# A change to a kernel

A Trainium2 kernel in raw Bass for eight cores. Each change is traced through the code before it is run; then its result is given, and at the end why.

## The reference

~~~python
import jax, jax.numpy as jnp
from jax import lax
import numpy as np
D_MODEL = 1024
BATCH = 8
SEQ = 2048
DEPTH = 1
DEC_BATCH = 128
DEC_SEQ = 1
PAST_LEN = 16384
PAGE_SIZE = 128
N_META = 16
POOL_WINDOWS = (2, 4, 8, 16)
N_POOL_GROUPS = len(POOL_WINDOWS)
POOL_WIDTH = D_MODEL // 2
POOL_GC = POOL_WIDTH // N_POOL_GROUPS
POOL_OUT_GC = D_MODEL // N_POOL_GROUPS
POOL_BUF = max(POOL_WINDOWS) - 1
CONV_WIDTH = D_MODEL // 2
CONV_W = 3
D_FF = 2816
EPS = 1e-6
IN_SIZES = (POOL_WIDTH, CONV_WIDTH, CONV_WIDTH, CONV_WIDTH, D_MODEL, D_MODEL)
IN_SPLITS = tuple(int(s) for s in np.cumsum(IN_SIZES)[:-1])
IN_TOTAL = int(sum(IN_SIZES))
kernel_name = "pool_shortconv_gated_hybrid_step"
def rmsnorm(x, g):
    xf = x.astype(jnp.float32)
    y = xf * lax.rsqrt(jnp.mean(xf * xf, axis=-1, keepdims=True) + EPS)
    return (y * g.astype(jnp.float32)).astype(x.dtype)
def causal_dwconv(x, buf, w):
    T = x.shape[1]
    xp = jnp.concatenate([buf.astype(x.dtype), x], axis=1)
    y = xp[:, 0:T] * w[0]
    for k in range(1, CONV_W):
        y = y + xp[:, k:k + T] * w[k]
    return y, xp[:, T:]
def multiscale_pool(u, buf, pos0, w_pool, scale):
    B, T, _ = u.shape
    up = jnp.concatenate([buf.astype(u.dtype), u], axis=1)
    cs = jnp.cumsum(up.astype(jnp.float32), axis=1)
    cs = jnp.pad(cs, ((0, 0), (1, 0), (0, 0)))
    hi = cs[:, POOL_BUF + 1:POOL_BUF + 1 + T]
    pos = (pos0 + jnp.arange(T)).astype(jnp.int32)
    uf = u.astype(jnp.float32)
    outs = []
    for g, w in enumerate(POOL_WINDOWS):
        sl = slice(g * POOL_GC, (g + 1) * POOL_GC)
        lo = cs[:, POOL_BUF + 1 - w:POOL_BUF + 1 - w + T, sl]
        cnt = jnp.minimum(w, pos + 1).astype(jnp.float32)[None, :, None]
        outs.append((hi[..., sl] - lo) / cnt - uf[..., sl])
    pooled = jnp.stack(outs, axis=2).astype(u.dtype)
    mixed = jnp.einsum('btgc,gco->btgo', pooled, w_pool).reshape(B, T, D_MODEL)
    return mixed * scale, up[:, T:]
def trunk_layer(x, pos0, buf_pool, buf_conv, buf_ffn, w_in, w_pool, pool_scale, w_conv,
                w_conv_out, w_o, w_up, w_ffn_conv, w_down, g_pre_mix, g_post_mix,
                g_pre_ffn, g_post_ffn):
    h = rmsnorm(x, g_pre_mix)
    z = h @ w_in
    u, v, bg, cg, ga, gb = jnp.split(z, IN_SPLITS, axis=-1)
    a, new_pool = multiscale_pool(u, buf_pool, pos0, w_pool, pool_scale)
    cv, new_conv = causal_dwconv(cg * v, buf_conv, w_conv)
    b = (bg * cv) @ w_conv_out
    merged = jax.nn.sigmoid(ga) * a + jax.nn.sigmoid(gb) * b
    x = x + rmsnorm(merged @ w_o, g_post_mix)
    h = rmsnorm(x, g_pre_ffn)
    upc, new_ffn = causal_dwconv(h @ w_up, buf_ffn, w_ffn_conv)
    gate, val = jnp.split(upc, 2, axis=-1)
    y = (jax.nn.silu(gate) * val) @ w_down
    x = x + rmsnorm(y, g_post_ffn)
    return x, new_pool, new_conv, new_ffn
def setup_inputs(seed: int = 0) -> dict:
    key = jax.random.key(seed)
    ks = jax.random.split(key, 20)
    f32 = jnp.float32
    nrm = lambda k, shape, s: jax.random.normal(k, shape, f32) * s
    return {
        "x_prompt": nrm(ks[0], (BATCH, SEQ, D_MODEL), 1.0),
        "x_sample": nrm(ks[1], (DEC_BATCH, DEC_SEQ, D_MODEL), 1.0),
        "state_pool": nrm(ks[2], (DEPTH, DEC_BATCH, POOL_BUF, POOL_WIDTH), 1.0),
        "state_conv": nrm(ks[3], (DEPTH, DEC_BATCH, CONV_W - 1, CONV_WIDTH), 1.0),
        "state_ffn": nrm(ks[4], (DEPTH, DEC_BATCH, CONV_W - 1, 2 * D_FF), 1.0),
        "meta_tokens": nrm(ks[5], (N_META, D_MODEL), 1.0),
        "w_in": nrm(ks[6], (DEPTH, D_MODEL, IN_TOTAL), D_MODEL ** -0.5),
        "w_pool": nrm(ks[7], (DEPTH, N_POOL_GROUPS, POOL_GC, POOL_OUT_GC), POOL_GC ** -0.5),
        "pool_scale": 1.0 + nrm(ks[8], (DEPTH, D_MODEL), 0.05),
        "w_conv": nrm(ks[9], (DEPTH, CONV_W, CONV_WIDTH), CONV_W ** -0.5),
        "w_conv_out": nrm(ks[10], (DEPTH, CONV_WIDTH, D_MODEL), CONV_WIDTH ** -0.5),
        "w_o": nrm(ks[11], (DEPTH, D_MODEL, D_MODEL), D_MODEL ** -0.5),
        "w_up": nrm(ks[12], (DEPTH, D_MODEL, 2 * D_FF), D_MODEL ** -0.5),
        "w_ffn_conv": nrm(ks[13], (DEPTH, CONV_W, 2 * D_FF), CONV_W ** -0.5),
        "w_down": nrm(ks[14], (DEPTH, D_FF, D_MODEL), D_FF ** -0.5),
        "g_pre_mix": 1.0 + nrm(ks[15], (DEPTH, D_MODEL), 0.05),
        "g_post_mix": 1.0 + nrm(ks[16], (DEPTH, D_MODEL), 0.05),
        "g_pre_ffn": 1.0 + nrm(ks[17], (DEPTH, D_MODEL), 0.05),
        "g_post_ffn": 1.0 + nrm(ks[18], (DEPTH, D_MODEL), 0.05),
    }
def reference(x_prompt, x_sample, state_pool, state_conv, state_ffn, meta_tokens, w_in, w_pool,
              pool_scale, w_conv, w_conv_out, w_o, w_up, w_ffn_conv, w_down, g_pre_mix,
              g_post_mix, g_pre_ffn, g_post_ffn):
    meta = jnp.broadcast_to(meta_tokens.astype(x_prompt.dtype)[None], (BATCH, N_META, D_MODEL))
    xp = jnp.concatenate([meta, x_prompt], axis=1)
    xs = x_sample
    zp_pool = jnp.zeros((BATCH, POOL_BUF, POOL_WIDTH), xp.dtype)
    zp_conv = jnp.zeros((BATCH, CONV_W - 1, CONV_WIDTH), xp.dtype)
    zp_ffn = jnp.zeros((BATCH, CONV_W - 1, 2 * D_FF), xp.dtype)
    pp, pc, pf, sp, sc, sf = [], [], [], [], [], []
    for l in range(DEPTH):
        params = (w_in[l], w_pool[l], pool_scale[l], w_conv[l], w_conv_out[l], w_o[l], w_up[l],
                  w_ffn_conv[l], w_down[l], g_pre_mix[l], g_post_mix[l], g_pre_ffn[l],
                  g_post_ffn[l])
        xp, np_, nc_, nf_ = trunk_layer(xp, 0, zp_pool, zp_conv, zp_ffn, *params)
        pp.append(np_); pc.append(nc_); pf.append(nf_)
        xs, ns_p, ns_c, ns_f = trunk_layer(xs, PAST_LEN, state_pool[l], state_conv[l],
                                           state_ffn[l], *params)
        sp.append(ns_p); sc.append(ns_c); sf.append(ns_f)
    y_prompt = xp[:, N_META:]
    y_sample = xs
    return (y_prompt, y_sample, jnp.stack(pp), jnp.stack(pc), jnp.stack(pf),
            jnp.stack(sp), jnp.stack(sc), jnp.stack(sf))
~~~

## The kernel

This version passes the check below. Parts that the changes do not touch are left out, as marked.

~~~python
import numpy as np
import concourse.bass as bass
import concourse.mybir as mybir
from concourse.bass_utils import run_bass_kernel_spmd
F32 = mybir.dt.float32
BF16 = mybir.dt.bfloat16
AF = mybir.ActivationFunctionType
ALU = mybir.AluOpType
AX = mybir.AxisListType
NCORES = 8
NS = 16
D = 1024
KC = 8
DFF = 2816
FC = 22
EPS = 1e-6
WINS = (2, 4, 8, 16)
NTOK = 2080
TA = (512, 392, 392, 392, 392)
OA = (0, 512, 904, 1296, 1688)
NTA = 5
NMX = 512
NA = 392
SCA = NA - NS
TB_N = (448, 464, 448, 448, 256)
OB = (0, 448, 912, 1360, 1808)
NTB = 5
NB = 464
FH = FC // 2
HW = FH * 128
JORD = [j for i in range(FH) for j in (i, FH + i)]
NBL = TB_N[-1]
# ... lines 33 to 39 stand in the diff
C_WF = 52
C_IC = 184
C_EPS = 248
FSEQ = (("v", 0), ("c", 0), ("v", 1), ("c", 1), ("u", 0), ("v", 2), ("c", 2), ("b", 0),
        ("b", 1), ("v", 3), ("c", 3), ("b", 2), ("u", 1), ("b", 3), ("u", 2), ("u", 3))
NRAW = (7, 7)
M0, M1 = 9, 12
# ... lines 47 to 51 left out
class _Op:
    __slots__ = ("idx", "eng", "fn", "dma", "deps", "sig", "sem", "val", "dur", "byts", "pri",
                 "start", "end", "succ", "nd", "tab", "flt", "off")
class Sched:
# ... lines 56 to 60 left out
    def add(self, eng, fn, r=(), w=(), dma=False, dur=0.0, byts=0, pri=0, tab=None, after=(), flt=False):
# ... lines 62 to 64 left out
        op.pri, op.off = 0.0, pri
        op.sig, op.sem, op.val, op.tab, op.flt = False, None, 0, tab, flt
        raw, oth = set(), set()
        lw, rd = self.last_w, self.readers
        rt, wt = self._tok(r), self._tok(w)
        for t in rt:
            if t in lw:
                raw.add(lw[t])
# ... lines 73 to 83 left out
        deps = set(raw)
# ... lines 85 to 239 left out
    def emit(self, eng, e):
        known = {}
        ops = self.ops
        for op in self.seqs[eng]:
            need = {}
            for d in op.deps:
                dop = ops[d]
                k = id(dop.sem)
                if k not in need or need[k][1] < dop.val:
                    need[k] = (dop.sem, dop.val, dop.end)
# ... lines 250 to 259 left out
def build_nc():
    from contextlib import ExitStack
    nc = bass.Bass("TRN2", target_bir_lowering=False)
    def din(name, shape):
        return nc.dram_tensor(name, list(shape), F32, kind="ExternalInput").ap()
    def dout(name, shape):
        return nc.dram_tensor(name, list(shape), F32, kind="ExternalOutput").ap()
# ... lines 267 to 279 left out
    y_last = dout("y_last", [NBL, D])
# ... lines 281 to 286 left out
    w_dns = nc.dram_tensor("w_dns", [5, 4, 128, HW], BF16).ap()
    xtok = nc.dram_tensor("xtok", [NBL, D], F32).ap()
# ... lines 289 to 291 left out
    big = stack.enter_context(nc.sbuf_tensor("big", [128, SBW], F32))
    ps = stack.enter_context(nc.psum_tensor("ps", [128, 4096], F32))
    class Buf:
        def __init__(self, off, n, width, bf16=False):
            self.off, self.n, self.width, self.bf16 = off, n, width, bf16
            self.cw = width // 2 if bf16 else width
            assert off % GR == 0 and self.cw % GR == 0, (off, self.cw)
            self.words = n * self.cw
            self.end = off + self.words
            assert self.end <= SBW, self.end
            flat = big[:, off:off + self.words]
            if bf16:
                flat = flat.bitcast(BF16)
            self.flat = flat
            self.ap = flat.rearrange("p (c n) -> p c n", c=n)
        def t(self, c0=0, n=None):
            n = self.n - c0 if n is None else n
            return ("sb", self.off + c0 * self.cw, n * self.cw)
    class Alloc:
        def __init__(self, lo):
            self.o = lo
        def __call__(self, n, width, bf16=False):
            b = Buf(self.o, n, width, bf16)
# ... lines 315 to 317 left out
    CSTB = com(1, 256)
# ... lines 319 to 322 left out
    SD = com(3, NMX)
# ... lines 324 to 330 left out
    def per_tile(n, bf16, offs):
        return [Buf(o, n, TA[t], bf16) for t, o in enumerate(offs)]
    al = Alloc(A0)
    o_merged = al(KC, NMX, True).off
    o_gt = al(4, NMX).off
    o_h1 = al(KC, NA, True).off
    POOLB = al(4, NMX, True)
    BGCVB = al(4, NMX, True)
    o_h0 = al(KC, NMX, True).off
    o_h2s = al(KC, NA, True).off
    UW, PW = NMX + 16, NMX + 8
    U = al(4, UW)
    P = al(4, PW)
    o_cv = al(2, NMX).off
    o_pt = al(2, UW).off
    F_END = al.o
    o_x = al(KC, NMX).off
    o_r = o_cv + 5 * NA + 32 + KC * NA
# ... lines 349 to 357 stand in the diff
    H2S = [XSQ2[0]] + per_tile(KC, True, [o_h2s] * NTA)[1:4] + [XSQ2[4]]
    MERGED = per_tile(KC, True, [o_merged] * NTA)
    RAW = [MERGED[0], Buf(o_gt, KC, NA, True)]
    PS = [(1, 0), (1, 2)] + [(0, None)] * 3
    H = per_tile(KC, True, [o_h1 if t % 2 else o_h0 for t in range(NTA)])
    GT = per_tile(4, False, [o_gt] * NTA)
    POOLED = per_tile(4, True, [POOLB.off, o_h2s] + [POOLB.off] * 3)
    BGCV = per_tile(4, True, [BGCVB.off, POOLED[1].end] + [BGCVB.off] * 3)
    CV = [Buf(o_cv, 2, NMX), Buf(o_r, 3, NA)] + [Buf(o_cv, 3, NA)] * 3
    PT = [Buf(o_pt, 2, UW), Buf(CV[1].end, 2, NA + 16)] + [Buf(CV[2].end, 2, NA + 16)] * 3
    assert PT[2].end <= X[2].off and BGCV[1].end <= U.off and PT[1].end <= R[0].end
    ST_POOL = Buf(o_h2s, 4, 15 * NS)
    class Blocks:
        def __init__(self, offs):
            self.b = [Buf(o, 1, KC * 128, True) for o in offs]
        def ap(self, i):
            return self.b[i].ap[:, 0, :]
        def t(self, i):
            return self.b[i].t()
    BW = KC * 64
    NMID = 12
    NR, NW = 3, 4
    W_UP = Blocks([W0 + BW * i for i in range(16)] + [U.off + BW * i for i in range(NMID)] +
                  [W0 + BW * (16 + i) for i in range(16)])
    assert U.off + BW * NMID <= F_END
    DW = FC * 64
    ring = Alloc(W_POOL.off)
    W_DN = [ring(1, FC * 128, True) for _ in range(4)]
    WQ = {(4, 1): Buf(W0, 4, HW, True), (0, 0): Buf(W0 + 2 * DW, 4, HW, True),
          (4, 0): Buf(W0 + 16 * BW + 1024, 4, HW, True), (0, 1): Buf(W_DN[2].off, 4, HW, True)}
# ... lines 388 to 390 left out
    bl = Alloc(GT[4].end)
    h2a = bl(KC, TB_N[0] + 8, True)
    assert Y.end <= h2a.off and h2a.end <= POOLB.off
    STG = Buf(bl.o, 1, 200)
    assert STG.end <= POOLB.off
    TB.append(bl(2, NB))
    g0 = bl(FC, TB_N[0], True)
    assert h2a.off >= GT[4].end and g0.end <= U.off, (h2a.off, g0.end)
    bl = Alloc(U.off + BW * NMID)
    g1 = bl(FC, NB, True)
# ... lines 401 to 408 stand in the diff
    assert SB5.end <= W_DN[3].end
    bl = Alloc(XSQ2[4].end)
    h2b = bl(KC, NB + 8, True)
    PRE = Buf(h2b.off + 800, 44, NS)
    PREW = Buf(ST_CONV.off - 44 * NS, 44, NS)
    H2, G = [h2a, h2b], [g0, g1]
    ST_FFN = Buf(h2b.off, 44, 2 * NS)
    assert ST_FFN.end <= PREW.off and PRE.end <= h2b.end <= ST_CONV.off
    TAIL = Buf(h2b.off, 1, 44 * 18)
    assert XSQ2[0].end <= ST_CONV.off
    bl = Alloc(U.off)
    X3 = [Buf(W0 + 4 * DW, 4, TB_N[3]), bl(4, TB_N[3])]
    assert X3[0].end <= W0 + 16 * BW
    G4B = bl(1, D)
    XTOK = [bl(1, D), Buf(W0 + 16 * BW, 1, D)]
    YTOK = [bl(1, D), bl(1, D)]
    JUNK = bl(1, 512, True)
    assert bl.o <= U.off + BW * NMID
    ROWS = (0, 4, 1, 5, 2, 6, 3, 7)
    VSUM = {4: ((1, 0), (1, 1), ALU.add), 3: ((0, 0), (0, 1), ALU.add), 2: ((0, 0), (1, 1), ALU.add),
            1: ((0, 1), (1, 1), ALU.subtract), 0: ((0, 0), (1, 0), ALU.subtract)}
    def wdn_load(s):
        m, buf = ROWS[s], W_DN[s % NW]
        wload(buf, w_dn[m:m + 1], 0, after=[last_pe[0]])
    def wdn_store(s):
        m, buf = ROWS[s], W_DN[s % NW]
        sp_dma(w_dnb[m], buf.flat, [buf.t()], [("wdb", m)], 128 * FC * 128 * 2, after=[last_pe[0]])
    st_rr = [0]
    def wsum(m):
        bufs = [W_DN[(2 * m + i) % NW] for i in range(2)]
        for v, ((r0, h0), (r1, h1), op) in VSUM.items():
            for c, (lo, n) in enumerate(((0, HW),) if m < 2 else ((0, 768), (768, HW - 768))):
                o = WST[m // 2][st_rr[0] % len(WST[m // 2])]
                st_rr[0] += 1
                i0, i1 = (bufs[r].flat[:, h * HW + lo:h * HW + lo + n] for r, h in ((r0, h0), (r1, h1)))
                dve(lambda e, o=o, i0=i0, i1=i1, op=op, n=n: e.tensor_tensor(out=o.flat[:, 0:n], in0=i0, in1=i1, op=op),
                    [x.t() for x in (bufs[r0], bufs[r1])], [o.t()], n, rate=2.0, after=[last_pe[0]])
                sp_dma(w_dns[v, m, :, lo:lo + n], o.flat[:, 0:n], [o.t()], [("wds", v, m, c)], 128 * n * 2)
    STEPS = [(p, md) for p in "FGABCDE" for md in range(2)]
    WSRC = {"A": 2, "B": 1, "E": 0, "F": 4, "G": 3}
    QSRC = {"C": (4, 1), "D": (0, 0)}
    RING = [(t, p, md) for t in range(1, NTB - 1) for p, md in STEPS if t < NTB - 2 or p in WSRC]
# ... lines 451 to 459 left out
    def sw_load(s):
        if s >= len(RING):
            return
        _, p, md = RING[s]
        buf = W_DN[s % NR]
        src, dep = w_src(p, md)
        sp_dma(buf.flat.rearrange("p (m c) -> p m c", m=2), src, dep, [buf.t()], 128 * 2 * HW * 2, after=[last_pe[0]])
    def q_load(r0, o, md):
        buf = WQ[(r0, o)]
# ... lines 469 to 472 left out
    def bank(b, n, lo=0):
        return ps[:, b * 512 + lo:b * 512 + n]
    S = Sched()
    bank_rr = [0]
    SB = 7
# ... lines 478 to 481 left out
    KCST = CSTB.t()
    def act(fn, r, w, n, psum=False, ap=0, **k):
        return S.add("act", fn, r, w, dur=n / 1.2 + (170 if psum else 200) + 93 * ap, **k)
    def dve(fn, r, w, n, psum=False, stt=False, rate=1.0, **k):
        S.add("dve", fn, r, w, dur=n / (0.96 * rate) + 155 + (55 if stt else 0), **k)
    def pool_tt(fn, r, w, n, **k):
        S.add("pool", fn, r, w, dur=n * 2.17 + 100, **k)
    last_pe = [None]
# ... lines 490 to 498 left out
    def sp_dma(out, in_, r, w, byts, pri=0, after=()):
        return S.add("sp", lambda e: e.dma_start(out=out, in_=in_), r, w, dma=True, byts=byts, pri=pri, after=after)
    def pool_dma(out, in_, r, w, byts, acc=False, mx=4096, pri=0, after=()):
        if acc:
            return S.add("pool", lambda e: e.dma_start(out=out, in_=in_, accum_op=ALU.add, max_dma_last_dim=mx),
                         r, w, dma=True, byts=byts, pri=pri, after=after)
        return S.add("pool", lambda e: e.dma_start(out=out, in_=in_, max_dma_last_dim=mx), r, w, dma=True,
                     byts=byts, pri=pri, after=after)
    BL = KC * 128
    def wload(buf, src, m, after=()):
        rows, per = buf.n // src.shape[0], src.shape[2]
        return pool_dma(buf.flat[:, m * per:(m + 1) * per], src[m], [], [buf.t(m * rows, rows)], 128 * per * 4, mx=2048,
                        after=after)
    up_next = [0]
    def wup(n):
        i, hi = up_next[0], min(44, up_next[0] + n)
        up_next[0] = hi
        for k in range(i, hi):
            pool_dma(W_UP.ap(k), w_up[k], [], [W_UP.t(k)], 128 * BL * 4, mx=2048, after=[last_pe[0]])
    def load_x(t, parts, after=()):
        st, N = 4 // parts, TA[t]
        return [sp_dma(X[t].flat[:, q * st * 2 * N:(q + 1) * st * 2 * N].rearrange("p (c n) -> p c n", c=st),
                       xT[t][q * st:(q + 1) * st].rearrange("c p n -> p c n"),
                       [], [X[t].t(2 * q * st, 2 * st)], 128 * 2 * st * N * 4, after=after) for q in range(parts)]
    HSB = Buf(ST_CONV.off - 180, 1, 180)
    HS = HSB.ap[:, 0, 0:176].rearrange("p (j h c) -> p j h c", h=2, c=2)
    assert h2b.end <= HSB.off
# ... lines 526 to 529 left out
    def sums(sq, n, lo=0, flt=2500.0):
        pe([(bank(SB, n, lo), ONES, sq.ap[:, r, lo:n]) for r in range(2)], [ONESB.t(), sq.t(0, 2)], [("ps", SB)], n - lo, flt=flt)
    def ln_exp(i, n, sq=None, lo=0, ps_out=False, pri=0, after=()):
        s = SD.ap[:, i, lo:n]
        out, tok = (bank(SB, n, lo), ("ps", SB)) if ps_out else (s, SD.t(i, 1))
        act(lambda e: e.activation(out=s, in_=bank(SB, n, lo), func=AF.Ln, bias=cc(C_EPS)),
            [("ps", SB), "eps"], [SD.t(i, 1)], n, psum=True, ap=1, tab="ln", pri=pri, after=after)
        if sq is None:
            act(lambda e: e.activation(out=out, in_=s, func=AF.Exp, scale=-0.5), [SD.t(i, 1)], [tok], n, tab="ln", pri=pri)
            return
        s2 = SD.ap[:, sq, lo:n]
        act(lambda e: e.activation(out=s2, in_=s, func=AF.Exp, scale=-0.5), [SD.t(i, 1)], [SD.t(sq, 1)], n, tab="ln")
        act(lambda e: e.activation(out=s, in_=s, func=AF.Exp, scale=-1.0), [SD.t(i, 1)], [SD.t(i, 1)], n, tab="ln")
    def rstd(sq, i, sq2, n, lo=0, flt=2500.0):
        tree(sq, n)
        sums(sq, n, lo, flt=flt)
        ln_exp(i, n, lo=lo, sq=sq2)
    def prenorm_sq(t, q):
        sq = H[t]
        N = TA[t]
        act(lambda e: e.activation(out=sq.ap[:, 2 * q:2 * q + 2, 0:N], in_=X[t].ap[:, 2 * q:2 * q + 2, :], func=AF.Square),
            [X[t].t(2 * q, 2)], [sq.t(2 * q, 2)], 2 * N)
    def prenorm(t):
        for q in range(4):
            prenorm_sq(t, q)
        rstd(H[t], *(PS[t] if t > 1 else PS[t][::-1]), TA[t])
        for k in range(KC):
            prenorm_h(t, k)
    def prenorm_h(t, k):
# ... lines 559 to 565 stand in the diff
        N = TA[t]
        wb = W_IN.ap[:, jj, :].rearrange("p (k c) -> p k c", k=KC)
        pe([(bank(b, N, lo), wb[:, k, :], hb.ap[:, k, lo:N]) for k in range(k0, k1)], [W_IN.t(jj, 1), hb.t(k0, k1 - k0)],
           [("ps", b)], N - lo, start=k0 == 0, stop=k1 == KC)
    cv_rr = [0] * NTA
    cv_of = {}
    def conv_c(t, c):
        last = t == NTA - 1
        N, lo = TA[t], lo_of(t, LO)
# ... lines 575 to 581 left out
        act(lambda e: e.activation(out=cv, in_=p[:, 2 + lo:2 + N], func=AF.Copy, scale=cc(C_WC + c)),
            [P.t(c, 1), KCST], [T], N, ap=1)
        for k in (1, 2):
            dve(lambda e, k=k: e.scalar_tensor_tensor(out=cv, in0=p[:, 2 + k + lo:2 + k + N], scalar=cc(C_WC + 4 * k + c),
                                                      in1=cv, op0=ALU.mult, op1=ALU.add),
                [P.t(c, 1), T, KCST], [T], N, stt=True)
        if last:
            cs = cb.ap[:, s, SCA:NA]
            sc = ST_CONV.ap[:, c, :].rearrange("p (r s) -> p r s", r=2)
            dve(lambda e: e.tensor_scalar(out=cs, in0=sc[:, 0, :], scalar1=cc(C_WC + c), scalar2=None, op0=ALU.mult),
                [ST_CONV.t(), KCST, T], [T], NS)
            dve(lambda e: e.scalar_tensor_tensor(out=cs, in0=sc[:, 1, :], scalar=cc(C_WC + 4 + c), in1=cs,
                                                 op0=ALU.mult, op1=ALU.add), [ST_CONV.t(), KCST, T], [T], NS)
            dve(lambda e: e.scalar_tensor_tensor(out=cs, in0=p[:, 4 + SCA:4 + NA], scalar=cc(C_WC + 8 + c), in1=cs,
                                                 op0=ALU.mult, op1=ALU.add), [P.t(c, 1), KCST, T], [T], NS)
        else:
            act(lambda e: e.activation(out=p[:, 2:4], in_=p[:, N + 2:N + 4], func=AF.Copy), [P.t(c, 1)], [P.t(c, 1)], 2)
    def pool_c(t, c):
        last = t == NTA - 1
        N, lo = TA[t], lo_of(t, LO)
# ... lines 602 to 617 left out
        dve(lambda e: e.scalar_tensor_tensor(out=po[:, lo:N], in0=cur[:, 16 + lo:W], scalar=1.0 / w, in1=u[:, 16 + lo:W],
                                             op0=ALU.mult, op1=ALU.subtract), [ct, U.t(c, 1)], [pd.t(c, 1)], N, stt=True)
        tm = RED.ap[:, c, :]
        if t == 0 and w > LO:
            dve(lambda e: e.tensor_tensor(out=tm[:, lo:16], in0=cur[:, 16 + lo:32],
                                          in1=CST[:, C_IC + 16 * c + lo:C_IC + 16 * c + 16],
                                          op=ALU.mult), [ct, KCST], [RED.t(c, 1)], NS)
            dve(lambda e: e.tensor_tensor(out=po[:, lo:16], in0=tm[:, lo:16], in1=u[:, 16 + lo:32], op=ALU.subtract),
                [RED.t(c, 1), U.t(c, 1), pd.t(c, 1)], [pd.t(c, 1)], NS)
        if last:
            dve(lambda e: e.tensor_tensor(out=tm, in0=tm, in1=u[:, 16 + SCA:W], op=ALU.add),
                [RED.t(c, 1), U.t(c, 1)], [RED.t(c, 1)], NS)
            dve(lambda e: e.scalar_tensor_tensor(out=po[:, SCA:NA], in0=tm, scalar=1.0 / w, in1=u[:, 16 + SCA:W],
                                                 op0=ALU.mult, op1=ALU.subtract),
# ... lines 632 to 634 left out
    def load_states():
        sp_dma(ST_POOL.flat.rearrange("p (c n) -> p c n", c=4), st_pool_d, [], [ST_POOL.t()], 128 * 960 * 4,
               after=[wo[7]])
        sp_dma(ST_CONV.flat, st_conv_d, [], [ST_CONV.t()], 128 * 128 * 4, after=[wo[7]])
        for c, w in enumerate(WINS):
# ... lines 640 to 643 left out
            else:
                dve(lambda e, c=c, w=w, sp_c=sp_c: e.tensor_reduce(
                    out=RED.ap[:, c, :], in_=sp_c[:, 16 - w:15, :].rearrange("p r s -> p s r"), axis=AX.X, op=ALU.add),
                    [ST_POOL.t(c, 1)], [RED.t(c, 1)], NS * w)
    cv_wait, cv_free = [[] for _ in range(NTA)], [x.n for x in CV]
    def conv_ready(t):
        while cv_wait[t] and cv_free[t]:
            cv_free[t] -= 1
            conv_c(t, cv_wait[t].pop(0))
    def F_lo(t, i):
        return lo_of(t, {"u": 0, "b": LO}.get(FSEQ[i][0], LOP))
    def F_block(t, i, b=None):
        kind, c = FSEQ[i]
        N, lo = TA[t], F_lo(t, i)
# ... lines 658 to 664 stand in the diff
            if raw:
                dve(lambda e: e.tensor_tensor(out=pv, in0=src, in1=SD.ap[:, PS[t][1], lo:N], op=ALU.mult),
                    [("ps", b), SD.t(PS[t][1], 1)], [P.t(c, 1)], N)
            else:
                act(lambda e: e.activation(out=pv, in_=src, func=AF.Copy), [("ps", b)], [P.t(c, 1)], N, psum=True)
        elif kind == "c":
            pv = P.ap[:, c, 4 + lo:4 + N]
            dve(lambda e: e.tensor_tensor(out=pv, in0=src, in1=pv, op=ALU.mult), [("ps", b), P.t(c, 1)], [P.t(c, 1)], N)
            cv_wait[t].append(c)
            conv_ready(t)
        elif kind == "u":
            u = U.ap[:, c, 16:16 + N]
            if raw:
                dve(lambda e: e.tensor_tensor(out=u, in0=src, in1=SD.ap[:, PS[t][0], 0:N], op=ALU.mult),
                    [("ps", b), SD.t(PS[t][0], 1)], [U.t(c, 1)], N)
# ... lines 680 to 682 left out
        else:
            bg, cb, s = BGCV[t], CV[t], cv_of[(t, c)]
            dve(lambda e: e.tensor_tensor(out=bg.ap[:, c, lo:N], in0=src, in1=cb.ap[:, s, lo:N], op=ALU.mult),
# ... lines 686 to 688 left out
    def small_states():
        sg = STG.ap[:, 0, :]
        for lo, n, src, buf in ((0, 15, U.ap[:, :, 16 + SCA - 15:16 + SCA], U), (60, 2, P.ap[:, :, 4 + SCA - 2:4 + SCA], P),
                                (68, NS, U.ap[:, :, 16 + SCA:16 + NA], U), (132, NS, P.ap[:, :, 4 + SCA:4 + NA], P)):
            S.add("pool", lambda e, lo=lo, n=n, src=src: e.tensor_copy(
                out=sg[:, lo:lo + 4 * n].rearrange("p (c n) -> p c n", c=4), in_=src), [buf.t()], [STG.t()], dur=250)
        sp_dma(o_small, sg[:, 0:196], [STG.t()], ["o1"], 128 * 196 * 4)
# ... lines 696 to 700 left out
    def gates(t, m):
        N, lo = TA[t], lo_of(t, LO)
        out = []
        for i in range(2):
            b, g = next_bank(), gt()
            win_group(t, 16 + 2 * m + i, b, lo, H[t])
            act(lambda e, b=b, g=g: e.activation(out=GT[t].ap[:, g, lo:N], in_=bank(b, N, lo), func=AF.Sigmoid),
# ... lines 708 to 710 left out
    def merge(t, m, ga, gb):
        N, lo = TA[t], lo_of(t, LO)
# ... lines 713 to 716 left out
        pe([(bank(bp, N, lo), W_POOL.ap[:, m, :], pd.ap[:, m // 2, lo:N])], [W_POOL.t(m, 1), pd.t(m // 2, 1)], [("ps", bp)],
           N - lo)
        dve(lambda e: e.scalar_tensor_tensor(out=A_, in0=bank(bp, N, lo), scalar=cc(C_PS + m), in1=A_, op0=ALU.mult,
                                             op1=ALU.mult), [("ps", bp), G_.t(ga, 1), KCST], [G_.t(ga, 1)], N, stt=True)
        wc = W_CO.ap[:, m, :].rearrange("p (k c) -> p k c", k=4)
        pe([(bank(bo, N, lo), wc[:, k, :], bg.ap[:, k, lo:N]) for k in range(4)], [W_CO.t(m, 1), bg.t()], [("ps", bo)], N - lo)
# ... lines 723 to 727 left out
        N, lo = TA[t], lo_of(t, LO)
# ... lines 729 to 732 left out
        N, lo = TA[t], lo_of(t, LO)
# ... lines 734 to 739 left out
        for k0, k1 in ((0, 6), (6, 7), (7, 8)):
# ... lines 741 to 754 left out
        N, lo = TA[t], lo_of(t, LO)
# ... lines 756 to 778 left out
        N, lo = TA[t], lo_of(t, LO)
# ... lines 780 to 791 left out
    def load_h2(t):
        lo, n = T0B + OB[t] - 2, TB_N[t] + 2
        hb = H2[t % 2]
# ... lines 795 to 798 left out
    def pair(t, q):
        j = JORD[q]
        last = t == NTB - 1
        hb, gb = H2[t % 2], G[t % 2]
# ... lines 803 to 819 left out
        for bk, hs, tk in pieces:
            if t:
                act(lambda e, bk=bk, hs=hs: e.activation(out=bk[:, :, 0:2], in_=hs, func=AF.Copy), [("hs", j)], tk, 4)
        for bk, hs, tk in pieces:
# ... lines 824 to 826 left out
        for b, fj, tt, tok in hv:
# ... lines 828 to 843 left out
    def sample_cols(lo, hi, pri=0):
# ... lines 845 to 853 left out
        tok = [("sm", h, lo) for h in range(2)]
        own = [YTOK[1].t()] if lo == 0 else []
        for h in range(2):
# ... lines 857 to 860 left out
            dve(lambda e, h=h, o=o: e.tensor_tensor(out=o, in0=o, in1=pr[:, h, :, lo:hi, :], op=ALU.add), [tok[h], PRE.t()], [tok[h]], n,
                pri=pri)
# ... lines 863 to 904 left out
    def wdown(t, i):
# ... lines 906 to 923 left out
        src = bank(b, N).rearrange("p (m c) -> p m c", m=2)
        def y(r2, half):
            return Y.ap[:, r2 + 2 * md:r2 + 2 * md + 2, half * h:half * h + h], [("sb", Y.off + (r2 + 2 * md + x) * Y.cw + half * h, h)
                                                                                 for x in range(2)]
        def put(r2, half, scale=1.0):
            o, tk = y(r2, half)
            act(lambda e: e.activation(out=o, in_=src, func=AF.Copy, scale=scale), [("ps", b)], tk, N, psum=True)
        def acc(r2, half, op):
            o, tk = y(r2, half)
            dve(lambda e: e.tensor_tensor(out=o, in0=o, in1=src, op=op), [("ps", b)] + tk, tk, N)
# ... lines 934 to 947 left out
        elif p == "D":
# ... lines 949 to 952 left out
        if p in "DE":
            first = p == "D" and md == 0
            r0, m0 = 0 if first else 2, (4 if p == "E" else 0) + 2 * md
            act(lambda e: e.activation(out=YSQ.ap[:, r0:r0 + 2, 0:N], in_=Y.ap[:, m0:m0 + 2, 0:N], func=AF.Square),
                [Y.t(m0, 2)], [YSQ.t(r0, 2)], 2 * N)
            if not first:
                dve(lambda e: e.tensor_tensor(out=YSQ.ap[:, 0:2, 0:N], in0=YSQ.ap[:, 0:2, 0:N], in1=YSQ.ap[:, 2:4, 0:N],
                                              op=ALU.add), [YSQ.t()], [YSQ.t(0, 2)], 2 * N, rate=2.0)
    def epi_y(t):
        N = TB_N[t]
        last = t == NTB - 2
        sums(YSQ, N, flt=1000.0 if last else 2500.0)
        ln_exp(0, N, ps_out=True, pri=-104e3 if last else 0, after=silu if last else ())
        lo = T0B + OB[t]
        for q in (0, 2, 1, 3):
            for m in (2 * q, 2 * q + 1):
                dve(lambda e, m=m: e.scalar_tensor_tensor(out=Y.ap[:, m, 0:N], in0=Y.ap[:, m, 0:N], scalar=cc(C_G4 + m),
                                                          in1=bank(SB, N), op0=ALU.mult, op1=ALU.mult),
                    [Y.t(m, 1), ("ps", SB), KCST], [Y.t(m, 1)], N, stt=True, pri=-102e3 if last else -8000.0)
            if last:
                y2, x2 = Y.ap[:, 2 * q:2 * q + 2, 0:N], X3[q // 2].ap[:, 2 * (q % 2):2 * (q % 2) + 2, 0:N]
                tt = dve if q % 2 else pool_tt
                tt(lambda e, y2=y2, x2=x2: e.tensor_tensor(out=y2, in0=y2, in1=x2, op=ALU.add),
                   [Y.t(2 * q, 2), X3[q // 2].t(2 * (q % 2), 2)], [Y.t(2 * q, 2)], 2 * N, after=[prod[0]], pri=-90e3)
                sp_dma(yT[:, 2 * q:2 * q + 2, lo:lo + N], y2, [Y.t(2 * q, 2)], [("yo", t, q)], 128 * 2 * N * 4)
                continue
# ... lines 979 to 993 stand in the diff
        col = lambda i: RED.ap[:, :, :].rearrange("p a b -> p (a b)")[:, 4 * i:4 * i + 1]
        ctk = lambda i: ("sb", RED.off + 4 * i, 4)
        nx = [0]
        def new():
            nx[0] += 1
            return nx[0] - 1
        for u, groups in enumerate((((1, 0, 4), (0, 0, 4)), ((1, 0, 4), (0, 0, 2), (0, 2, 4)))):
            bias = None
            for gi, (h, m0, m1) in enumerate(groups):
                n = 128 * (m1 - m0)
                c0 = 512 * h + 128 * m0
                b = next_bank()
                out = bank(b, n).rearrange("p (m c) -> p m c", c=128)
                ks = [2 * i + (x ^ h) for x in range(2) for i in range(FH)]
                cuts = [0, FH, FC]
                if u == 0 and gi == 0:
                    ks = list(range(1, 15, 2)) + list(range(0, 16, 2)) + list(range(15, FC))
                    cuts = [0, 7, 15] + list(range(16, FC + 1))
                for a, z in zip(cuts, cuts[1:]):
                    x = ks[a] % 2
                    wq = WQ[(4 * h, x)]
                    pe([(out, gb.ap[:, k, 128 * u:128 * u + 128], wq.ap[:, m0:m1, 64 * (k - x):64 * (k - x) + 128]) for k in ks[a:z]],
                       [wq.t(m0, m1 - m0)] + [("sb", gb.off + k * gb.cw + 64 * u, 64) for k in ks[a:z]], [("ps", b)], n,
                       start=a == 0, stop=z == FC)
                lastg = gi == len(groups) - 1
                sc = new()
# ... lines 1020 to 1029 stand in the diff
                                                                      scalar2=None, op0=ALU.add),
                        [ctk(sc)] + ([] if bias is None else [ctk(bias)]), [ctk(o)], 1)
                    bias = o
            r = new()
            l = new()
            act(lambda e, l=l, sc=sc, p=bias: e.activation(out=col(l), in_=col(sc), func=AF.Ln, bias=col(p)),
                [ctk(sc), ctk(bias)], [ctk(l)], 1, ap=1, tab="ln")
            act(lambda e, l=l, r=r: e.activation(out=col(r), in_=col(l), func=AF.Exp, scale=-0.5), [ctk(l)], [ctk(r)], 1, tab="ln")
            for c0, n in ((512, 512), (0, 512)):
                yk, xk = YTOK[u].ap[:, 0, c0:c0 + n], XTOK[u].ap[:, 0, c0:c0 + n]
                tk = ("sb", YTOK[u].off + c0, n)
                dve(lambda e, yk=yk, xk=xk, r=r: e.scalar_tensor_tensor(out=yk, in0=yk, scalar=col(r), in1=xk, op0=ALU.mult,
                                                                        op1=ALU.add),
                    [tk, ctk(r), XTOK[u].t()], [tk], n, stt=True)
                sp_dma(y_last[128 * u:128 * u + 128, c0:c0 + n], yk, [tk], [("yl", u, c0)], 128 * n * 4)
    def pre_ffn_load():
        sp_dma(ST_FFN.flat, st_ffn_d, [], [ST_FFN.t()], 128 * 1408 * 4, after=[last_pe[0]])
    def pre_ffn():
        st = ST_FFN.flat.rearrange("p (c r s) -> p c r s", c=44, r=2)
# ... lines 1049 to 1051 left out
        S.add("pool", lambda e: e.tensor_tensor(out=st[:, :, 0, :], in0=st[:, :, 0, :], in1=w0b, op=ALU.mult),
              [ST_FFN.t(), KCST], [ST_FFN.t()], dur=du, after=[last_pe[0]])
        S.add("pool", lambda e: e.tensor_tensor(out=st[:, :, 1, :], in0=st[:, :, 1, :], in1=w1b, op=ALU.mult),
              [ST_FFN.t(), KCST], [ST_FFN.t()], dur=du, after=[last_pe[0]])
        S.add("pool", lambda e: e.tensor_tensor(out=PREW.ap, in0=st[:, :, 0, :], in1=st[:, :, 1, :], op=ALU.add),
              [ST_FFN.t()], [PREW.t()], dur=du)
        sp_dma(pre_d, PREW.flat, [PREW.t()], ["pre"], 128 * 44 * NS * 4)
    def warm(n):
        pe([(bank(6, 128), ONES, ONES)] * n, [ONESB.t()], [("ps", 6)], 128)
    N0 = TA[0]
    PARTS0 = ((0, 2), (2, 2), (4, 2), (6, 1), (7, 1))
    xs0 = []
    for q, (k, m) in enumerate(PARTS0):
        xs0.append(sp_dma(X[0].ap[:, k:k + m, :], xT[0][k:k + m].rearrange("c p n -> p c n"), [], [X[0].t(k, m)],
                          128 * m * N0 * 4, pri=-2e6 + 4e4 * q))
        if q == 0:
            sp_dma(CST, cst, [], [KCST], 128 * 256 * 4, pri=-2e6 + 2e4)
    S.add("pool", lambda e: e.memset(ONES, 1.0 / D), [], [ONESB.t()], dur=200, pri=-1e6)
    S.add("pool", lambda e: e.memset(U.ap[:, :, 0:16], 0.0), [], [U.t()], dur=150, pri=-1e6)
    S.add("dve", lambda e: e.memset(cc(C_EPS), EPS), [KCST], ["eps"], dur=100)
    warm(60)
    for i in range(16):
        wload(W_IN, w_in, i, after=[xs0[0 if i < 6 else 1]] if i > 3 else [])
    wload(W_POOL, w_pool, 0, after=[xs0[1]])
# ... lines 1076 to 1078 left out
        wload(W_CO, w_co, m, after=[xs0[1]])
    for q in range(4):
        pool_dma(X[1].flat[:, 2 * q * NA:2 * (q + 1) * NA], xT[1][q], [], [X[1].t(2 * q, 2)],
                 128 * 2 * NA * 4, after=[xs0[1]])
    b0 = [next_bank() for _ in range(4)]
    for k, m in PARTS0:
        act(lambda e, k=k, m=m: e.activation(out=XSQ2[0].ap[:, k:k + m, :], in_=X[0].ap[:, k:k + m, :], func=AF.Square),
            [X[0].t(k, m)], [XSQ2[0].t(k, m)], m * N0)
# ... lines 1087 to 1113 left out
    seq = [(0, i) for i in range(NRAW[0], M0)] + [(1, i) for i in range(NRAW[1])] + [(0, i) for i in range(M0, M1)]
    for i in range(NRAW[1], 16):
        j = M1 + i - NRAW[1]
        seq += [(1, i)] + ([(0, j)] if j < 16 else [])
    bs = {}
    for t, i in seq:
        if (t, i) == (1, 0):
            bs = {(1, c): next_bank() for c in range(4)}
            for k0, k1 in ((0, 4), (4, 6), (6, 8)):
                for (_, c), b in bs.items():
                    win_group(1, c, b, F_lo(1, c), RAW[1], k0, k1)
        F_block(t, i, bs.get((t, i)))
    L = NTA - 1
# ... lines 1127 to 1142 left out
    load_x(2, 2, after=[wo[7]])
# ... lines 1144 to 1163 left out
        if i == 4:
            WO(L - 1)
            epi(L - 1)
    small_states()
    B(L)
    WO(L, split=True, hook=lambda: wup(1))
    load_h2(0)
# ... lines 1171 to 1177 stand in the diff
                                                   (4, 0, 1))]
    last_loads += [lambda q=q: sp_dma(X3[q].ap, yT[:, 4 * q:4 * q + 4, lo3:lo3 + TB_N[3]],
                                      [("y", a, q) for a in tiles_a(lo3, lo3 + TB_N[3])], [X3[q].t()], 128 * 4 * TB_N[3] * 4,
# ... lines 1181 to 1187 stand in the diff
        if t == 0:
            epi(L)
            load_h2(1)
        if t == 1:
            assert up_next[0] == 44
        if t == NTB - 1:
            sp_dma(PRE.flat, pre_d, ["pre"], [PRE.t()], 128 * 44 * NS * 4, pri=-15000.0)
        for j in range(FC):
            pair(t, j)
            if t == 0:
                wup(1)
            if 22 * t + j in EPX:
                epi_x(L, EPX.index(22 * t + j))
            if t == 0 and j in (12, 14, 16, 18):
                wdn_load((j - 12) // 2)
            if t == 1 and j in (0, 2):
# ... lines 1204 to 1216 stand in the diff
                    wdown(t - 1, i)
                    if SUMAT[t].get(i):
                        sumb(t - 1, SUMAT[t][i])
            if t > 0 and j == EPY[t - 1]:
                epi_y(t - 1)
            if t == 2 and j == 10:
                sp_dma(o_pool_sa, st_pool_d[:, :, NS:15 * NS], [], ["o3"], 128 * 896 * 4, after=[last_pe[0]])
                sp_dma(o_conv_st, st_conv_d, [], ["o5"], 128 * 128 * 4, after=[last_pe[0]])
            if t == 3 and j == 10:
                sp_dma(o_ffn_st, st_ffn_d, [], ["o7"], 128 * 1408 * 4, after=[last_pe[0]])
# ... lines 1227 to 1233 left out
    sample_cols(9, FH, -100e3)
    epi_y(NTB - 2)
    sp_dma(o_ffn_tail, TAIL.ap[:, 0, :], [("tail", j) for j in range(44)] + [TAIL.t()], ["o8"], 128 * 792 * 4)
# ... lines 1237 to 1241 left out
    with nc.Block() as block:
        @block.tensor
        def _(e):
            S.emit("pe", e)
        @block.scalar
        def _(e):
            S.emit("act", e)
        @block.vector
        def _(e):
            S.emit("dve", e)
        @block.gpsimd
        def _(e):
            S.emit("pool", e)
        @block.sync
        def _(e):
# ... lines 1257 to 1259 left out
def _blk(w, nk):
    K, C = w.shape
    return np.ascontiguousarray(w.reshape(nk, 128, C // 128, 128).transpose(1, 2, 0, 3))
def _vec(v):
    return v.reshape(-1, 128).T
_NC_CACHE = {}
def kernel(x_prompt, x_sample, state_pool, state_conv, state_ffn, meta_tokens, w_in, w_pool,
# ... lines 1267 to 1292 left out
    cst[:, C_WC:C_WC + 12] = wc.reshape(3, 4, 128).transpose(2, 0, 1).reshape(128, 12)
    wf = np.asarray(w_ffn_conv, f)[0]
    cst[:, C_WF:C_WF + 132] = wf.reshape(3, 44, 128).transpose(2, 0, 1).reshape(128, 132)
# ... lines 1296 to 1298 left out
    shared = {
        "w_in": np.ascontiguousarray(win_b.reshape(128, 32, -1).transpose(1, 0, 2)),
        "w_pool": np.ascontiguousarray(wpool_b.reshape(128, 1, -1).transpose(1, 0, 2)),
        "w_co": np.ascontiguousarray(wco_b.reshape(128, 8, -1).transpose(1, 0, 2)),
        "w_o": np.ascontiguousarray(wo_b.reshape(128, 8, -1).transpose(1, 0, 2)),
        "w_up": np.ascontiguousarray(wup_b.reshape(128, 44, -1).transpose(1, 0, 2)),
        "w_dn": np.ascontiguousarray(wdn_b.reshape(128, 8, -1).transpose(1, 0, 2)),
        "cst": cst,
        "g4": np.ascontiguousarray(np.broadcast_to(np.asarray(g_post_ffn, f)[0], (128, D))),
    }
    in_maps = []
    for b in range(NCORES):
        sl = slice(NS * b, NS * b + NS)
        X = np.concatenate([meta_tokens, x_prompt[b], x_sample[sl, 0]], axis=0)
        xt = X.reshape(NTOK, KC, 128).transpose(2, 1, 0)
        m = dict(shared)
        for t in range(NTA):
            m["xT%d" % t] = np.ascontiguousarray(
                xt[:, :, OA[t]:OA[t] + TA[t]].reshape(128, 4 if t else 8, -1).transpose(1, 0, 2))
        m["st_pool"] = np.ascontiguousarray(
            state_pool[0, sl].reshape(NS, 15, 4, 128).transpose(3, 2, 1, 0).reshape(128, 4, 15 * NS))
        m["st_conv"] = np.ascontiguousarray(
            state_conv[0, sl].reshape(NS, 2, 4, 128).transpose(3, 2, 1, 0).reshape(128, -1))
        m["st_ffn"] = np.ascontiguousarray(
            state_ffn[0, sl].reshape(NS, 2, 44, 128).transpose(3, 2, 1, 0).reshape(128, -1))
# ... lines 1324 to 1327 left out
    res = run_bass_kernel_spmd(nc, in_maps, core_ids=list(range(NCORES)))
    outs = res.results
    NSAMP = NS * NCORES
    y_prompt = np.zeros((B, 2048, D), f)
    y_sample = np.zeros((NSAMP, 1, D), f)
    nsp_p = np.zeros((1, B, 15, 512), f)
    nsc_p = np.zeros((1, B, 2, 512), f)
    nsf_p = np.zeros((1, B, 2, 2 * DFF), f)
    nsp_s = np.zeros((1, NSAMP, 15, 512), f)
    nsc_s = np.zeros((1, NSAMP, 2, 512), f)
    nsf_s = np.zeros((1, NSAMP, 2, 2 * DFF), f)
    for b in range(NCORES):
# ... lines 1340 to 1346 stand in the diff
        nsp_p[0, b] = sm[:, 0:60].reshape(128, 4, 15).transpose(2, 1, 0).reshape(15, 512)
        nsc_p[0, b] = sm[:, 60:68].reshape(128, 4, 2).transpose(2, 1, 0).reshape(2, 512)
        tail = r["o_ffn_tail"].reshape(128, 44, 18)
        nsf_p[0, b] = tail[:, :, 0:2].transpose(2, 1, 0).reshape(2, 2 * DFF)
        nsf_s[0, sl, 1] = tail[:, :, 2:18].transpose(2, 1, 0).reshape(NS, 2 * DFF)
        nsf_s[0, sl, 0] = r["o_ffn_st"].reshape(128, 44, 2, NS)[:, :, 1, :].transpose(2, 1, 0).reshape(NS, 2 * DFF)
        nsp_s[0, sl, 0:14] = r["o_pool_sa"].reshape(128, 4, 14, NS).transpose(3, 2, 1, 0).reshape(NS, 14, 512)
        nsp_s[0, sl, 14] = sm[:, 68:132].reshape(128, 4, NS).transpose(2, 1, 0).reshape(NS, 512)
        nsc_s[0, sl, 0] = r["o_conv_st"].reshape(128, 4, 2, NS)[:, :, 1, :].transpose(2, 1, 0).reshape(NS, 512)
        nsc_s[0, sl, 1] = sm[:, 132:196].reshape(128, 4, NS).transpose(2, 1, 0).reshape(NS, 512)
    return (y_prompt, y_sample, nsp_p, nsc_p, nsf_p, nsp_s, nsc_s, nsf_s)
~~~

## The check

Each version is built for the chip and then run in the instruction-level simulator with its race detector on. The run must end, and the outputs must be finite and agree with the reference within bounds. A version can fail by a data race, a semaphore race, a deadlock, NaN or inf, wrong values, a read of memory that it has not written, or a refusal by the build. The simulator fills memory that was never written with NaN and refuses most reads of bytes that still belong to an earlier tile. The race detector takes semaphore waits and drains, with what follows from them, as order. Queue order serves between TensorE's matmuls and transposes, except in the row-tile case below; on another engine it does not order a compute instruction's write after an earlier compute instruction's read, whatever the distance. It also counts as data races, when nothing orders them, two engines on one PSUM bank and 32-partition quadrant, reads included; two matmuls from different row tiles of one tiling mode into one bank and quadrant; and two Pool instructions in which different Q7 cores both read or both write the same 16 partitions, the cores being counted from each operand's start partition. A wait on an engine's compute instruction covers its earlier compute instructions. Most reads of SBUF or PSUM bytes last written under another tensor's name are refused, padding included.

## Change 1, to the kernel above

~~~diff
--- before.py
+++ after.py
@@ -33,7 +33,7 @@
 T0B = 16
 LO = T0B - 2
 LOP = LO - 2
-SBW = 52568
+SBW = 53080
 GR = 4
 C_G1, C_G2, C_G3, C_G4, C_PS = 0, 8, 16, 24, 32
 C_WC = 40
@@ -349,9 +349,10 @@
     o_sq2 = o_r + KC * NMX
     assert o_sq2 >= al.o
     al.o = o_sq2 + KC * NMX // 2
-    al.o = SBW - 8 * NS
+    XB = Buf(SBW - 512, 8, 64)
+    al.o = XB.off - 8 * NS
     ST_CONV = al(4, 2 * NS)
-    assert al.o <= SBW, al.o
+    assert al.o <= XB.off, al.o
     X = per_tile(KC, False, [o_x, W_O.off] + [o_cv + 5 * NA + 32] * 3)
     R = per_tile(KC, False, [o_r] + [X[2].end] * 4)
     XSQ2 = per_tile(KC, True, [o_sq2] + [R[1].end] * 4)
@@ -401,8 +402,8 @@
     YSQ = bl(4, NB, True)
     TB.append(Buf(SD.off + NMX, 2, NB))
     SA = Buf(XSQ2[4].end - FH * NB // 4, FH, NB // 2, True)
-    XTR = [Buf(o, 1, NBL) for o in (R[4].end, YSQ.end, R[4].off + 4 * NA)]
-    assert XTR[0].end <= SA.off and YSQ.off >= XTR[2].end and XTR[1].end <= R[4].end and YSQ.end >= R[4].off + 7 * NA
+    XTR = [(Buf(R[4].end, 8, 192), 0), (XB, 6)]
+    assert XTR[0][0].end <= XSQ2[4].end and YSQ.end <= R[4].end and YSQ.off >= R[4].off + 4 * NA
     WST = [Buf(Y.off + HW // 2 * i, 1, HW, True) for i in range(5)], [Buf(R[4].end + 384 * i, 1, 768, True) for i in range(4)]
     assert WST[0][4].end <= Y.end and WST[1][3].end <= SA.end and Y.end <= GT[4].end
     SB5 = Buf(W_DN[3].off, FH, NB // 2, True)
@@ -559,7 +560,7 @@
         hb = H[t]
         dve(lambda e: e.scalar_tensor_tensor(out=hb.ap[:, k, :], in0=X[t].ap[:, k, :], scalar=cc(C_G1 + k),
                                              in1=SD.ap[:, PS[t][0], 0:TA[t]], op0=ALU.mult, op1=ALU.mult),
-            [X[t].t(k, 1), SD.t(PS[t][0], 1), KCST], [hb.t(k, 1)], TA[t], stt=True)
+            [X[t].t(k, 1), SD.t(PS[t][0], 1), KCST], [hb.t(k, 1)], TA[t], stt=True, pri=2500.0 if t == 1 else 0)
     def lo_of(t, lo):
         return lo if t == 0 else 0
     def win_group(t, jj, b, lo, hb, k0=0, k1=KC):
@@ -658,7 +659,10 @@
         raw = t < 2 and i < NRAW[t]
         if b is None:
             b = next_bank()
-            win_group(t, i, b, lo, RAW[t] if raw else H[t])
+            hb, cut = (RAW[t], KC) if raw else (H[t], 4 if (t, i) == (0, NRAW[0]) else KC)
+            for k0, k1 in ((0, cut), (cut, KC)):
+                if k0 < k1:
+                    win_group(t, i, b, lo, hb, k0, k1)
         src = bank(b, N, lo)
         if kind == "v":
             pv = P.ap[:, c, 4 + lo:4 + N]
@@ -979,15 +983,20 @@
             pool_dma(yT[:, 2 * q:2 * q + 2, lo:lo + N], Y.ap[:, 2 * q:2 * q + 2, 0:N],
                      [Y.t(2 * q, 2)] + [("y", a, q // 2) for a in tiles_a(lo, lo + N)], [("yo", t, q)],
                      2 * 128 * 2 * N * 4, acc=True, mx=4096)
-    def x_tok(i, k):
-        sl = XTR[i % len(XTR)]
+    def x_tok(pos):
+        buf, first = XTR[pos >= 6]
+        w = buf.width // 32
+        k, tok = (pos + 4) % 8, ("xr", first)
         c0 = T0B + OB[NTB - 1] - OA[NTA - 1]
-        dve(lambda e: e.transpose(out=sl.ap[:, 0, :], in_=R[NTA - 1].ap[:, k, c0:c0 + NBL]), [R[NTA - 1].t(k, 1)], [sl.t()],
-            NBL, after=[last_pe[0]])
-        for b in range(4):
-            sp_dma(xtok[:, k * 128 + 32 * b:k * 128 + 32 * b + 32].rearrange("(c j) i -> j c i", j=32),
-                   sl.ap[32 * b:32 * b + 32, 0, :].rearrange("j (c i) -> j c i", i=32), [sl.t()], [("xt", k, b)],
-                   250e3)
+        o = buf.flat.rearrange("p (c g i) -> p c g i", c=8, i=32)[:, :, pos - first, :]
+        dve(lambda e: e.transpose(out=o, in_=R[NTA - 1].ap[:, k, c0:c0 + NBL].rearrange("p (c i) -> p c i", i=32)),
+            [R[NTA - 1].t(k, 1)] + ([tok] if pos > first else []),
+            [("xr", pos)] + ([buf.t()] if pos == first else []), NBL, after=[last_pe[0]])
+        if pos == first + w - 1:
+            for b in range(4):
+                sp_dma(xtok[:, b * 256 + 32 * first:b * 256 + 32 * (first + w)].rearrange("(c j) x -> j c x", j=32),
+                       buf.ap[32 * b:32 * b + 32], [buf.t()] + [("xr", x) for x in range(first, pos + 1)], [("xt", first, b)],
+                       32 * 8 * buf.width * 4)
     def down_last():
         t = NTB - 1
         gb = G[t % 2]
@@ -1020,10 +1029,11 @@
                 act(lambda e, b=b, n=n, sc=sc: e.activation(out=JUNK.ap[:, 0, 0:n], in_=bank(b, n), func=AF.Square,
                                                             scale=D ** -0.5, accum_out=col(sc)),
                     [("ps", b)], [JUNK.t(), ctk(sc)], n, psum=True)
-                yk = YTOK[u].ap[:, 0, c0:c0 + n]
-                tk = ("sb", YTOK[u].off + c0, n)
-                dve(lambda e, b=b, n=n, yk=yk, c0=c0: e.tensor_tensor(out=yk, in0=bank(b, n), in1=G4B.ap[:, 0, c0:c0 + n],
-                                                                      op=ALU.mult), [("ps", b), G4B.t()], [tk], n)
+                g0 = (4 * h + m0 + 4) % 8
+                mbi = lambda x: x.rearrange("p (m b i) -> p m b i", b=4, i=32)
+                yk = YTOK[u].ap[:, 0, :].rearrange("p (b g i) -> p g b i", b=4, i=32)[:, g0:g0 + m1 - m0]
+                dve(lambda e, b=b, n=n, yk=yk, c0=c0: e.tensor_tensor(out=yk, in0=mbi(bank(b, n)), in1=mbi(G4B.ap[:, 0, c0:c0 + n]),
+                                                                      op=ALU.mult), [("ps", b), G4B.t()], [YTOK[u].t()], n)
                 if not lastg:
                     o = new()
                     dve(lambda e, o=o, sc=sc, p=bias: e.tensor_scalar(out=col(o), in0=col(sc), scalar1=EPS if p is None else col(p),
@@ -1171,7 +1181,6 @@
     WD = [(8, 9, 11, 12, 14, 16, 18, 19), range(2, 16), (1, 2, 3, 4, 5, 6, 6, 7, 8, 9, 9, 10, 11, 12), (2, 3, 4, 5, 6, 7, 9, 10, 11, 13, 14, 15, 17, 18)]
     SUMAT = [{2: "A", 3: "B", 4: "C", 5: "D", 6: "E"}] * 4 + [{1: "A", 3: "B", 4: "C", 5: "D", 6: "E"}]
     EPY = (20, 17, 14, None)
-    XTJ = {0: 7, 1: 4, 3: 5, 4: 6, 7: 0, 9: 1, 11: 2, 13: 3}
     EPX = (14, 15, 16, 17, 18, 19, 20, 21)
     lo3 = T0B + OB[NTB - 2]
     last_loads = [lambda a=a: q_load(*a) for a in ((4, 1, 0), (4, 1, 1), (0, 0, 0), (0, 0, 1), (0, 1, 1), (0, 1, 0), (4, 0, 0),
@@ -1181,7 +1190,7 @@
                                       after=[last_pe[0]]) for q in range(2)]
     last_loads += [lambda: sp_dma(G4B.ap[:, 0, :], g4_d, [], [G4B.t()], 128 * D * 4, after=[last_pe[0]])]
     last_loads += [lambda u=u: sp_dma(XTOK[u].ap[:, 0, :], xtok[128 * u:128 * u + 128, :],
-                                      [("xt", k, b) for k in range(8) for b in range(4)], [XTOK[u].t()], 128 * D * 4,
+                                      [("xt", first, b) for _, first in XTR for b in range(4)], [XTOK[u].t()], 128 * D * 4,
                                       after=[last_pe[0]]) for u in range(2)]
     LAST = (6, 7, 9, 11, 12, 13, 17, 18, 14, 15, 16, 19, 20)
     for t in range(NTB):
@@ -1204,13 +1213,13 @@
                 for s in (j, j + 1):
                     wdn_store(s)
                 wsum(j // 2)
-            if t == 1 and j in XTJ:
-                x_tok(list(XTJ).index(j), XTJ[j])
+            if t == 1 and j < 8:
+                x_tok(j)
             for i in [i for i, x in enumerate(WD[t - 1]) if t > 0 and x == j]:
                 if t == 1:
                     wdown0(i)
-                    if i in (1, 3):
-                        wsum(2 + i // 2)
+                    if i in (4, 6):
+                        wsum(i // 2)
                     if i in (4, 5, 6):
                         sw_load(i - 4)
                 else:
@@ -1340,7 +1349,7 @@
         r = outs[b]
         sl = slice(NS * b, NS * b + NS)
         Y = np.concatenate([r["yT"].reshape(128, KC, NTOK - NBL).transpose(2, 1, 0).reshape(NTOK - NBL, D),
-                            r["y_last"].reshape(NBL, D)], axis=0)
+                            np.roll(r["y_last"].reshape(NBL, 4, 8, 32), 4, axis=2).transpose(0, 2, 1, 3).reshape(NBL, D)], axis=0)
         y_prompt[b] = Y[16:16 + 2048]
         y_sample[sl, 0] = Y[16 + 2048:]
         sm = r["o_small"]
~~~

### Trace

**Step 1. The hunks in order.**
- `SBW` goes from 52568 to 53080 words.
- `XB = Buf(SBW - 512, 8, 64)` is new, and `ST_CONV` is placed below it.
- `XTR` becomes two (buffer, first position) pairs, the first being 8×192 words at `R[4].end`.
- `prenorm_h` gains a `pri` for t = 1.
- `F_block` splits one group's K loop at 4 for (0, 7).
- `x_tok(pos)` transposes into a shared staging buffer and stores 6 or 2 chunks at once, with tokens `("xr", pos)`. The columns of `xtok` are permuted.
- `down_last` writes `YTOK` in the same permuted order and claims all of `YTOK[u].t()`.
- `XTJ` is removed.
- The `XTOK` loads depend on the new `("xt", first, b)` tokens.
- `x_tok(j)` runs at t = 1, j = 0..7.
- `wsum(2)` and `wsum(3)` move from i = 1, 3 to i = 4, 6.
- The host undoes the permutation.

**Step 2. Space.** 53080 × 4 = 212320 bytes per partition. The Trainium skill's SBUF page gives 224 KiB less 16 KiB of scratch, which is 212992. The sum fits with a few hundred bytes to spare, provided that lines 289 to 291 allocate nothing else in SBUF. `XB` covers 52568..53080. `ST_CONV` starts at 52568 − 128 = 52440, as before, and ends at 52568, so no old buffer moves.

**Step 3. Bounds of `XTR[0]`.** It holds 1536 words from `R[4].end`. `XSQ2[4].end` is `R[1].end` + 8·392/2 = `R[4].end` + 1568, so the assert holds. `SA` starts at +1568 − 1276 = +292, so `XTR[0]` now overlaps `SA`. It also overlaps all four `WST[1]` buffers (4 × 384 = 1536 words). Those claim the same `("sb", ...)` ranges, and the four stores read `buf.t()`. A writer added after them therefore waits for stores that themselves wait for every `("xr", x)`. The positions run at j = 0..5 and store at j = 5, while `wsum(2)` is added at j = 14. In between, j = 0 and 2 call `wsum(0)` and `wsum(1)`, which use `WST[0]` at `Y.off`. The overlap is covered on the printed lines.

**Step 4. The transposes.** For pos = 0, k = 4, and the output is `p c i` with c stride 192. For pos = 5, k = 1, and the stores go out. For pos = 6, k = 2 and w = 64 // 32 = 2, into `XB`. For pos = 7, k = 3, and the stores go out. Do positions 1 to 5 wait for earlier users of the buffer? Each reads `("xr", 0)`, whose writer also claims `buf.t()`, so they start after position 0, which waited. `R[4]` is read by `epi_x` at 22t + j = 14..21, all in t = 0. `YSQ` lies from chunk 4 on, and chunks 4..7 are read at j = 0..3, before `wdown0` begins at j = 8; tokens cover the write after read.

**Step 5. The layout.** A 32×32 block transpose sends feature 128k + 32b + i of token 32c + j to partition 32b + j, slot c, group pos − first, lane i. The store puts it at `xtok` row 32c + j, column 256b + 32·pos + i, with pos = (k + 4) % 8. In `down_last`, h = 1, m0 = 0 gives g0 = 0; h = 0, m0 = 0 gives 4; m0 = 2 gives 6. These equal pos for k = 4, 0 and 2. The host's `np.roll(..., 4, axis=2)` sets entry k from entry (k + 4) % 8. Layouts agree. The vector multiply has one PSUM input and one SBUF input, with three free dims, and its fp32 output goes to SBUF, which is legal.

**Step 6. The K split.** (0, 7) runs `win_group` for 0..4 and then 4..8 in one bank, with `start=k0 == 0` and `stop=k1 == KC`. `next_bank` is called once, and only the first part starts the accumulation. The new `pri` changes only scheduling. Both close.

**Step 7. The moved `wsum`: its inputs.** With `WD[0]` = (8, 9, 11, 12, 14, 16, 18, 19), i = 4 is j = 14, i = 5 is j = 16, and i = 6 is j = 18. `wsum(2)` reads `W_DN[0]`, `W_DN[1]`; `wsum(3)` reads `W_DN[2]`, `W_DN[3]`. `sw_load(0)`, `(1)` and `(2)` overwrite `W_DN[0]`, `[1]` and `[2]` at i = 4, 5 and 6, each after the `wsum` that reads its buffer. The loads of rows 2, 6, 3 and 7 stand in lines left out. On the printed lines the buffers are not overwritten too early.

**Step 8. The moved `wsum`: its outputs.** Who fills `w_dns` before `sw_load` reads it? `wsum(m)` stores `w_dns[v, m, :, ...]` with token `("wds", v, m, c)` for that one m. `RING` begins (1, F, 0), (1, F, 1), (1, G, 0), because `STEPS` alternates md inside each letter. `WSRC["F"]` is 4. The destination is viewed with `m=2`, and the outputs use rows `r2 + 2 * md` and the next, so md = 1 pairs m = 2 with m = 3. `w_src` itself is left out, but the shape `[5, 4, 128, HW]`, these rows and `WSRC` leave `w_dns[4, 2:4]` as the source for s = 1.

By add order:
- i = 4: `wsum(2)`, then `sw_load(0)`, which reads m = 0, 1, stored since j = 0 and 2.
- i = 5: `sw_load(1)`, which reads m = 2, 3.
- i = 6: `wsum(3)`, then `sw_load(2)`.

So `w_dns[4, 3]` is read by an operation added before its only producer. In the old code `wsum(3)` ran at i = 3, ahead of all three loads.

**Step 9. Could the dependency machinery still supply the order?** In `add`, a read takes its producer by `if t in lw: raw.add(lw[t])`. At i = 5 no writer of `("wds", 4, 3, c)` exists in `last_w`, so nothing is added. No later line returns to fix an earlier op's reads. The other ordering, `after=[last_pe[0]]`, names a matmul issued before i = 6. When `wsum(3)` stores, it finds `sw_load(1)` among the readers; `add` keeps readers and an `oth` set, whose handling is left out, but its purpose is to place that store after the load. That order makes the load come first on every schedule. Nothing else printed writes `w_dns`, an internal DRAM tensor.

**Step 10. Consequence.** The SP load for (1, F, 1) copies half of `W_DN[1]` from DRAM bytes that no instruction has written. They hold the simulator's NaN fill, and the t = 2 matmuls of step F would consume them.

**Step 11. Weighing.** Space, the permutation, the shared staging buffer and the split accumulation close. The certain fault is `sw_load(1)` at i = 5 before `wsum(3)` at i = 6. It is met first as a read of unwritten DRAM. If the checker lets that copy through, NaN follows in the matmuls. If the store were not held behind the load, a data race could be reported instead. The forecast is a failure by reading memory never written, with NaN next in likelihood.

Verdict before the run: it reads memory that it has not written, or goes out of bounds (chance of passing: 6 in 100).

### Result

The version produced NaN or inf.

~~~text
NonfiniteError: w_dns has 180224 nan elements, 50%
~~~

## Trying a fix

Step 8 found this. The count 180224 is 128 × 1408, one `m` of `w_dns[4, 2:4]`; it is 50% of the two that `sw_load(1)` copies, the half only `wsum(3)` fills. Both sums return to their old places, ahead of every `sw_load`.

~~~diff
--- before.py
+++ after.py
@@ -1219,6 +1219,6 @@
                 if t == 1:
                     wdown0(i)
-                    if i in (4, 6):
-                        wsum(i // 2)
+                    if i in (1, 3):
+                        wsum(2 + i // 2)
                     if i in (4, 5, 6):
                         sw_load(i - 4)
~~~

`wsum(2)` and `wsum(3)` are now added at j = 9 and 12, before the first ring load at j = 14, so every `("wds", v, m, c)` has its producer. The `XTR[0]` stores, added at j = 5, still precede the `WST[1]` writes, whose range tokens make them wait. No space total changes. The remaining risk is a fault in the new staging or the permuted output, which the early stop would have hidden. Passing is likely. Chance of passing: 85 in 100.

The patched version passed the check.

The run confirms the order fault: with `wsum(3)` ahead of `sw_load(1)`, the check passes. The patched version was not run on a chip. That the load's source is `w_dns[4, 2:4]` stays a guess at the left-out `w_src`. The patch cures the fault but gives up the later place of both sums. `wsum(2)` at i = 4 already preceded its reader, and `wsum(3)` at i = 5, before `sw_load(1)`, would also supply the order.

## Why change 1 failed

The rule is in the code: `add` takes a read's producer only `if t in lw`, so a writer added later gives the load no wait. A token gives a read its producer only when the writer stands earlier in program order. Before the change, `wsum(3)` at i = 3 preceded all three loads.

The result on a chip could not be relied on either (not run): the load would take whatever bytes the DRAM holds as down-projection weights. The Trainium skill's DMA page orders a dependent DMA only by the earlier one's completion semaphore, and this load waits for none from the `wsum(3)` stores.

The trace in hindsight. The forecast of a failure and of its cause was right. The class it named was not the one given: the verdict was a read of unwritten memory, and the run reports NaN, which step 11 put second. Step 8 decided it by laying the trips against `RING`, and step 9 showed that `add` gives no late producer. Step 11 is off in one point: it expected the NaN, if any, to show in the matmuls, while the message names `w_dns`, the source of the load.

Step 8 inferred the source rows without seeing `w_src`; the message fits that inference but names no rows. Step 9's claim that the load comes first "on every schedule" rested on the left-out handling of `oth`; the run shows one schedule. Step 2's question whether the larger `SBW` fits is settled, since the patched version keeps it and passes. The row loads of step 7 are not settled for the later places, because the patched version puts both sums back at i = 1 and 3.

To carry over. When a change moves a producer call in a builder that derives dependencies from program order, list every consumer call by loop trip and check that each token it reads has a writer added before it. A load that spans two rows needs both rows' producers first.
